# A change to a kernel

A Trainium2 kernel in raw Bass. Each change is traced through the code before it is run; then its result is given, and at the end why.

## The inputs

From the reference program:

~~~python
D_MODEL = 1024
BATCH = 1
SEQ = 128
DEPTH = 2
DEC_BATCH = 1
DEC_SEQ = 256
PAST_LEN = 128
GRID_W = 64
N_MIXERS = 2
N_A_LAYERS = (DEPTH + 1) // 2
N_B_LAYERS = DEPTH // 2
A_HEAD_DIM = 64
A_HEADS = D_MODEL // A_HEAD_DIM
A_KV_HEADS = 4
B_HEAD_DIM = 64
B_HEADS = D_MODEL // (2 * B_HEAD_DIM)
N_EXPERTS = 16
N_GROUPS = 4
EXPERTS_PER_GROUP = N_EXPERTS // N_GROUPS
TOP_K = 2
D_EXPERT = 512
N_MOD = 6
ROPE_THETA = 10000.0
Q_BLOCK = 128
EPS = 1e-6
kernel_name = 'hybrid_diffusion_gqa_diffattn_grouped_moe_step'
_drawn_inputs = setup_inputs
def setup_inputs(seed: int = 0) -> dict:
    key = jax.random.key(seed)
    ks = jax.random.split(key, 32)
    f32 = jnp.float32
    nrm = lambda k, shape, s: jax.random.normal(k, shape, f32) * s
    D = D_MODEL
    return {
        'x_prompt': nrm(ks[0], (BATCH, SEQ, D), 1.0),
        'x_sample': nrm(ks[1], (DEC_BATCH, DEC_SEQ, D), 1.0),
        'cache_k_a': nrm(ks[2], (DEC_BATCH, N_A_LAYERS, PAST_LEN, A_KV_HEADS, A_HEAD_DIM), 1.0),
        'cache_v_a': nrm(ks[3], (DEC_BATCH, N_A_LAYERS, PAST_LEN, A_KV_HEADS, A_HEAD_DIM), 1.0),
        'cache_k_b': nrm(ks[4], (DEC_BATCH, N_B_LAYERS, PAST_LEN, B_HEADS, 2, B_HEAD_DIM), 1.0),
        'cache_v_b': nrm(ks[5], (DEC_BATCH, N_B_LAYERS, PAST_LEN, B_HEADS, 2 * B_HEAD_DIM), 1.0),
        'c': nrm(ks[6], (DEC_BATCH, D), 1.0),
        'c_ctx': nrm(ks[7], (D,), 1.0),
        'w_mod': nrm(ks[8], (DEPTH, D, N_MOD * D), 0.5 * D ** -0.5),
        'b_mod': nrm(ks[9], (DEPTH, N_MOD * D), 0.02),
        'g_attn': 1.0 + nrm(ks[10], (DEPTH, D), 0.02),
        'g_ffn': 1.0 + nrm(ks[11], (DEPTH, D), 0.02),
        'w_qkv_a': nrm(ks[12], (N_A_LAYERS, D, (A_HEADS + 2 * A_KV_HEADS) * A_HEAD_DIM), D ** -0.5),
        'w_o_a': nrm(ks[13], (N_A_LAYERS, A_HEADS * A_HEAD_DIM, D), (A_HEADS * A_HEAD_DIM) ** -0.5),
        'g_q_a': 1.0 + nrm(ks[14], (N_A_LAYERS, A_HEAD_DIM), 0.02),
        'g_k_a': 1.0 + nrm(ks[15], (N_A_LAYERS, A_HEAD_DIM), 0.02),
        'w_qkv_b': nrm(ks[16], (N_B_LAYERS, D, 3 * D), D ** -0.5),
        'w_o_b': nrm(ks[17], (N_B_LAYERS, D, D), D ** -0.5),
        'lam_q1': nrm(ks[18], (N_B_LAYERS, B_HEAD_DIM), 0.1),
        'lam_k1': nrm(ks[19], (N_B_LAYERS, B_HEAD_DIM), 0.1),
        'lam_q2': nrm(ks[20], (N_B_LAYERS, B_HEAD_DIM), 0.1),
        'lam_k2': nrm(ks[21], (N_B_LAYERS, B_HEAD_DIM), 0.1),
        'g_sub_b': 1.0 + nrm(ks[22], (N_B_LAYERS, 2 * B_HEAD_DIM), 0.02),
        'w_router': nrm(ks[23], (D, N_EXPERTS), D ** -0.5),
        'b_router': nrm(ks[24], (N_EXPERTS,), 0.01),
        'w_gate': nrm(ks[25], (DEPTH, N_EXPERTS, D, D_EXPERT), D ** -0.5),
        'w_up': nrm(ks[26], (DEPTH, N_EXPERTS, D, D_EXPERT), D ** -0.5),
        'w_down': nrm(ks[27], (DEPTH, N_EXPERTS, D_EXPERT, D), D_EXPERT ** -0.5),
        'g_final': 1.0 + nrm(ks[28], (D,), 0.02),
    }
def setup_inputs(seed=0):
    import zlib
    import numpy as np
    out = dict(_drawn_inputs(seed))
    spreads = {}
    factors = {'g_attn': 2.943,
     'g_q_a': 8.0,
     'g_k_a': 3.014,
     'lam_q2': 2.893,
     'lam_k2': 2.685,
     'g_sub_b': 25.651,
     'g_final': 7.495,
     'cache_k_a': 8.0,
     'cache_v_a': 8.0,
     'cache_k_b': 8.0,
     'cache_v_b': 8.0}
    for name, (base, spread) in spreads.items():
        noise = np.random.default_rng([zlib.crc32(name.encode()), seed]).standard_normal(out[name].shape)
        drawn = base * np.exp(spread * noise) if base else spread * noise
        out[name] = __import__('jax').numpy.asarray(drawn.astype(out[name].dtype))
    for name, factor in factors.items():
        out[name] = (out[name] * factor).astype(out[name].dtype)
    return out
~~~

## The kernel

This version passes the check below. Parts that the changes do not touch are left out, as marked.

~~~python
from contextlib import ExitStack
import numpy as np
import concourse.bass as bass
from concourse import mybir
F32 = mybir.dt.float32
I32 = mybir.dt.int32
ALU = mybir.AluOpType
ACT = mybir.ActivationFunctionType
X = mybir.AxisListType.X
P = 128
D = 1024
NT = 3
KC = D // P
# ... lines 14 to 16 left out
CAP = 64
# ... lines 18 to 26 left out
C_ID, C_UP, C_ONE = 0, 128, 256
C_COS, C_SIN = 384, 512
C_REVE, C_REVG, C_THR, C_IOTA = 640, 656, 660, 665
C_TOK = C_IOTA + CAP
# ... lines 31 to 34 left out
C_QK = C_B + 2 * 2 * 8
C_SUB = C_QK + 2 * 64
C_LAM = C_SUB + P
C_WR = C_LAM
# ... lines 39 to 43 left out
C_N = C_WIDE + E
RANK_AT = [0, 1, 2] + [3 + r for r in (9, 5, 3, 6, 0, 7, 2, 8, 1, 10, 4, 11, 12)]
def chunks(w):
    d, n = w.shape[-2:]
    w = w.reshape(w.shape[:-2] + (P, d // P, n // 512, 512))
    return np.ascontiguousarray(np.moveaxis(w, -2, -4)).reshape(w.shape[:-4] + (n // 512, P, d // P * 512))
def chunks_kp(w):
    d, n = w.shape[-2:]
    w = w.reshape(w.shape[:-2] + (d // P, P, n // 512, 512))
    return np.ascontiguousarray(np.moveaxis(np.moveaxis(w, -4, -3), -2, -4)).reshape(w.shape[:-4] + (n // 512, P, d // P * 512))
def params(i):
    c = shape_constants()
    def cols(v):
        return np.moveaxis(v.reshape(v.shape[:-1] + (8, P)), -1, 0).reshape(P, -1)
# ... lines 58 to 64 stand in the diff
    c[:, C_B2:C_BEFORE] = cols(i["b_mod"].reshape(2, N_MOD, D)[:, 3:5])
    return c
def shape_constants():
    c = np.zeros((P, C_N), np.float32)
    c[:, C_ID:C_ID + P] = np.eye(P)
# ... lines 70 to 89 left out
def hybrid_step_kernel(nc, t_):
    with ExitStack() as ctx:
# ... lines 92 to 94 left out
        def S(name):
            if name not in sems:
                sems[name] = ctx.enter_context(nc.semaphore(name))
            return sems[name]
# ... lines 99 to 113 left out
        def at(name, l, n):
            if name.endswith("_more"):
                return tile_sem(name, l), n
            return S(name), n + (FIRST[name] if l == 1 else 0)
# ... lines 118 to 123 left out
        gate_ffn = sb("gate_ffn", [P, 2, D])
        cf = sb("cf", [P, C_N])
        modsb = sb("modsb", [P, 12, P])
        cs = sb("cs", [P, KC, 32])
        cvec = sb("cvec", [P, 2, KC])
        colp = sb("colp", [P, 2, 2, KC])
        a1 = sb("a1", [P, 2, KC])
        rope_qk = sb("rope_qk", [P, 2, 2, 2, 64])
        small = sb("small", [P, 16])
        ss = sb("ss", [P, 64])
        rs = sb("rs", [P, 64])
        nm = sb("nm", [P, 2, 2])
        sm = sb("sm", [P, 4, 2])
        rsm = sb("rsm", [P, 4, 2])
        work = sb("work", [P, 19520])
# ... lines 139 to 142 left out
        rkm = sb("rkm", [P, E * NT])
        rkq = sb("rkq", [P, E * NT])
        rkx = sb("rkx", [P, NT])
        PS = ctx.enter_context(nc.psum_tensor("PS", [P, 8, 512], F32))
# ... lines 147 to 153 stand in the diff
        bcol2 = cf[:, C_B2:C_BEFORE].rearrange("p (l m k) -> p l m k", l=2, m=2)
        w2 = modsb[:, 4:6, :].rearrange("p v (k e) -> p v k e", k=KC)
        shifted = modsb[:, 6:8, :].rearrange("p v (k e) -> p v k e", k=KC)
        colp2 = modsb[:, 8, 0:32].rearrange("p (v m k) -> p v m k", v=2, m=2)
        a2 = modsb[:, 8, 32:48].rearrange("p (v k) -> p v k", v=2)
        cbc = modsb[:, 8, 48:80].rearrange("p (v e) -> p v e", v=2)
        ident = cf[:, C_ID:C_ID + P]
        upper = cf[:, C_UP:C_UP + P]
        ones = cf[:, C_ONE:C_ONE + P]
        W_R1, W_R2, W_R3, W_V, W_KT, W_P, W_SQ = 0, 3072, 6144, 9216, 13312, 17408, 18944
        r1 = work[:, W_R1:W_R1 + 3072]
        r2 = work[:, W_R2:W_R2 + 3072]
        r3 = work[:, W_R3:W_R3 + 3072]
        hT = r1.rearrange("p (k n) -> p k n", k=KC)
        qT = r1.rearrange("p (k n) -> p k n", k=KC)
# ... lines 169 to 171 left out
        oT = r3.rearrange("p (k n) -> p k n", k=KC)
        v = work[:, W_V:W_V + 4096].rearrange("p (t n) -> p t n", t=4)
        kc = gate_bc[:, 0, :]
        kT = work[:, W_KT:W_KT + 4096].rearrange("p (k n) -> p k n", k=KC)
        pr_ = work[:, W_P:W_P + 1536].rearrange("p (i m n) -> p i m n", i=2, m=2)
        gate_flat = gate_bc[:].rearrange("p a b -> p (a b)")
# ... lines 178 to 184 stand in the diff
        hperm = r1.rearrange("p (t n) -> p t n", t=NT)
        gbc = work[:, W_V:W_V + 1024]
        junk = [work[:, W_R2 + 1024 * t:W_R2 + 1024 * (t + 1)] for t in range(NT)]
        hTr = work[:, W_V + 1024:W_V + 3072].rearrange("p (i b n) -> p i b n", i=2, b=2)
        sbc = work[:, W_KT:W_KT + 4096].rearrange("p (v m n) -> p v m n", v=2, m=2)
        W_E, W_S = 3072, 3072 + 3 * SLOT
        xTp = gate_flat[:, 0:1024].rearrange("p (k n) -> p k n", k=KC)
        sg = gate_flat[:, 1024:1536].rearrange("p (b n) -> p b n", b=2)
        hE = gate_flat[:, 1536:2048].rearrange("p (b n) -> p b n", b=2)
        xTx = work[:, W_S:W_S + 512].rearrange("p (k n) -> p k n", k=KC)
        hTt = work[:, W_S + 512:W_S + 1024].rearrange("p (b c n) -> p b c n", b=2, c=2)
        ys = work[:, W_S + 1024:W_S + 2560].rearrange("p (b n) -> p b n", b=3)
        hotp = work[:, W_S + 2560:W_S + 2944].rearrange("p (t n) -> p t n", t=NT)
        hot1 = modsb[:, 4:7, :]
        hotx = work[:, W_S + 2944:W_S + 3136].rearrange("p (t n) -> p t n", t=NT)
        wE = [ring[:, 0:3, :], ring[:, 3:6, :], work[:, W_E:W_S].rearrange("p (m n) -> p m n", m=3)]
        yk = [ring[:, 4 + k, 0:3072].rearrange("p (t n) -> p t n", t=NT) for k in range(2)]
        wT = [xTx.rearrange("p k n -> p (k n)")[:, 0:NT * P], modsb[:].rearrange("p a b -> p (a b)")[:, D:D + NT * P]]
        JOIN = (2, 4, 6)
        gate_join = work[:, W_S + 3136:W_S + 4160].rearrange("p (v n) -> p v n", v=2)
# ... lines 205 to 235 left out
        jobs, _ = plan()
        uses = [0] * (3 * DEEP)
        place = {}
# ... lines 239 to 252 left out
        def mod_nth(l, j):
            return {1: 2, 2: 1}.get(j, j) if l == 0 else j
# ... lines 255 to 260 left out
        def _(sp):
            freed = [None] * NSLOT
            def load(kind, l, j):
                s, _ = place[(kind, l, j)]
# ... lines 265 to 267 left out
                src = {"mod": t_["w_mod"][l], "qkv": wqkv[l], "wo": wo[l]}[kind]
                if (kind, l, j) == ("qkv", 0, 0):
                    sp.dma_start(ring[:, s, 0:2048], src[j][:, 0:2048]).then_inc(w_ready[s], 16)
                    return
                sp.dma_start(ring[:, s, :], src[j]).then_inc(w_ready[s], 16)
            def part(l, i, m, half, before, e=None):
                w = (t_["w_gate"], t_["w_up"], t_["w_down"])[m]
                src = w[l, i:i + 1] if e is None else w[l, bass.ds(e, 1)]
                sp.wait_ge(*before)
                slot = 3 * (i % DEEP) + m
                to, sem = wE[i % DEEP][:, m, 2048 * half:2048 * (half + 1)], (w_second if half else w_ready)[slot]
                sp.dma_start(to, src.rearrange("a p n -> (a p) n")[:, 2048 * half:2048 * (half + 1)]).then_inc(sem, 16)
# ... lines 280 to 307 left out
            for lo, hi in ((C_ID, C_UP), (C_G, C_QK)):
                sp.dma_start(cf[:, lo:hi], t_["params"][:, lo:hi]).then_inc(S("ld_par"), 16)
            for kind, l, j, _s in jobs:
                load(kind, l, j)
                if (kind, l, j) == ("qkv", 0, 0):
                    for lo, hi in ((C_UP, C_G), (C_QK, C_N)):
                        sp.dma_start(cf[:, lo:hi], t_["params"][:, lo:hi]).then_inc(S("ld_rest"), 16)
# ... lines 315 to 327 left out
        def _(pool):
# ... lines 329 to 334 left out
            def mod_store(l):
                pool.wait_ge(S("mod_bias"), 64)
                pool.wait_ge(*at("mod_sb", l, 12))
# ... lines 338 to 340 left out
            def row_bc(dst, l, vec, m, sem):
                pool.dma_start(dst, bc(mod_d[l, vec, m * D:(m + 1) * D])).then_inc(S(sem), 16)
# ... lines 343 to 401 left out
            pool.dma_start(y_d[(E - 2) * CAP:].rearrange("r n -> (r n)").rearrange("(p c n) -> p c n", p=P, n=512),
                           zero.unsqueeze(1).to_broadcast([P, XT + 2, 512])).then_inc(S("y_cleared"), 16)
# ... lines 404 to 416 left out
            for t in range(NT):
                pool.wait_ge(S("y_ready"), t + 1)
                dst = t_["y_prompt"] if t == 0 else t_["y_sample"][P * (t - 1):P * t, :]
                pool.dma_start(dst, yk[0][:, t, :]).then_inc(S("y_out"), 16)
            pool.wait_ge(S("y_out"), 16 * NT)
        steps = [(t, pr) for t in range(NT) for pr in range(8)]
# ... lines 423 to 430 stand in the diff
            return [0] if t == 0 else [1, 2, 3]
        def kcols(t):
            return slice(0, P) if t == 0 else slice(P, 4 * P)
        QK_BANK = (1, 3, 5, 6)
# ... lines 435 to 443 left out
            return out
        @block.tensor
        def _(pe):
            def slot_ready(kind, l, j):
# ... lines 448 to 464 stand in the diff
                    pe.wait_ge(S("cols_ready"), 1)
                for j in js:
                    tr = pe.transpose(PS[:, bank, P * j:P * (j + 1)], modsb[:, j, :], ident)
                tr.then_inc(S("cols_turned"), 1)
            def norm_transposes(l, t):
                pe.wait_ge(*at("xn_ready", l, t + 1))
                for half in range(2):
                    g = 2 * t + half
                    for c in range(4):
                        tr = pe.transpose(PS[:, g, P * c:P * (c + 1)], xn[:, t, P * (4 * half + c):P * (4 * half + c + 1)], ident)
                    tr.then_inc(S("xn_turned"), 1)
            def first_projection():
                s = slot_ready("qkv", 0, 0)
                for half in range(2):
                    if half:
                        pe.wait_ge(w_second[s], 16)
                    for t in range(NT):
                        pe.wait_ge(*at("hT_act" if half else "hT_dve", 0, t + 1))
                        for k in range(4 * half, 4 * half + 4):
                            if t == 2 and k == 2:
                                turn_cols(0, 6, (1, 3))
                            mm = pe.matmul(PS[:, 2 * t, :], hT[:, k, P * t:P * (t + 1)], ring[:, s, 512 * k:512 * (k + 1)],
                                           start=(k == 0), stop=(k == KC - 1))
                        if half:
                            mm.then_inc(S("qkv_done"), 1)
# ... lines 490 to 495 left out
            def add_rows(l, t):
                pe.wait_ge(*at("r_ready", l, t + 1))
                for g in range(2):
                    mm = pe.matmul(PS[:, JOIN[t] + g, :], ident, yk[0][:, t, 512 * g:512 * (g + 1)], start=False, stop=t > 0)
                if t:
                    mm.then_inc(S("joined"), 1)
            def project(l, kind, nslots, lhs, ready, within=None, first=0):
                for j in range(first, nslots):
                    s = slot_ready(kind, l, j)
                    for t in range(NT):
# ... lines 506 to 510 left out
                        for k in range(KC):
                            if within:
                                within(j, t, k)
                            mm = pe.matmul(PS[:, 2 * t, :], lhs[:, k, P * t:P * (t + 1)], ring[:, s, 512 * k:512 * (k + 1)],
                                           start=(k == 0), stop=(k == KC - 1))
                        mm.then_inc(S(f"{kind}_done"), 1)
# ... lines 517 to 530 left out
            def qk_transposes(l):
# ... lines 532 to 534 left out
                for n, (what, b, a, cnt) in enumerate(qk_groups(l)):
# ... lines 536 to 543 left out
                    for c in range(cnt):
                        i = a + c
                        if what == "k":
                            src = kc[:, P * i:P * (i + 1)] if b == 3 else k_[:, b, P * i:P * (i + 1)]
                        else:
                            src = q[:, b, P * i:P * (i + 1)]
                        tr = pe.transpose(PS[:, QK_BANK[n % 4], P * c:P * (c + 1)], src, ident)
                    tr.then_inc(S("qk_turned"), 1)
            def scores(l, i):
                t, pr = steps[i]
                nk = P * len(blocks_of(t))
# ... lines 555 to 561 left out
                for m in range(2):
                    mm = pe.matmul(PS[:, 2 * (i % 2) + m, 0:nk], qT[64 * m:64 * m + 64, pr, P * t:P * (t + 1)],
                                   kT[64 * m:64 * m + 64, pr // 4 if l == 0 else pr, kcols(t)], start=True, stop=True)
                mm.then_inc(S("s_done"), 1)
            def turn_p(l, i):
                t, pr = steps[i]
# ... lines 568 to 573 left out
                for m in range(2 if l == 0 else 1):
                    for c in range(len(blocks_of(t))):
                        tr = pe.transpose(PS[:, pT_bank(l, i, m), P * c:P * (c + 1)], pr_[:, i % 2, m, P * c:P * (c + 1)], ident)
                tr.then_inc(S("p_turned"), 1)
            def times_v(l, i):
                t, pr = steps[i]
# ... lines 580 to 583 left out
                if i or l:
                    pe.wait_ge(*at("o_copied", l, i))
                for m in range(2 if l == 0 else 1):
                    for c, b in enumerate(bl):
                        if l == 0:
                            g = 2 * (pr // 4) + m
                            out, vals = PS[:, 6, 64 * m:64 * m + 64], v[:, b, 64 * g:64 * g + 64]
                        else:
                            out, vals = PS[:, 6, 0:P], v[:, b, P * pr:P * (pr + 1)]
                        mm = pe.matmul(out, ptt[:, i % 2, m, P * c:P * (c + 1)], vals, start=(c == 0), stop=(c == len(bl) - 1))
# ... lines 594 to 606 stand in the diff
                for g in (2 * t, 2 * t + 1):
# ... lines 608 to 614 stand in the diff
                    for u in ((0, 1), (), (2,))[t]:
                        o_transposes(l, u)
                    pe.wait_ge(*at("oT_dve", l, t + 1))
# ... lines 618 to 624 stand in the diff
            def sum_shifts(l):
                pe.wait_ge(S("cols_ready"), 3 * l + 3)
                pe.matmul(PS[:, 7, 0:256], ones, shifted.rearrange("p v k e -> p (v k e)"),
                          start=True, stop=True).then_inc(S("cols_turned"), 1)
            def x_turn(l, t, sides):
                B = (1, 3) if t % 2 == 0 else (5, 7)
                for half in sides:
                    pe.wait_ge(*at("x_attn", l, NT * half + t + 1))
                    if t == 1 and half:
                        pe.wait_ge(S("cols_ready"), 3 * l + 4)
                    if t == 2:
                        pe.wait_ge(*at("hr_dve" if half else "hr_act", l, 1))
                    for c in range(4):
                        tr = pe.transpose(PS[:, B[half], P * c:P * (c + 1)],
                                          x[:, t, P * (4 * half + c):P * (4 * half + c + 1)], ident)
                    tr.then_inc(S("hr_turned"), 1)
            def logits(l, t, sides=(0, 1)):
                if t == 0:
                    pe.wait_ge(S("cols_ready"), 3 * l + 3)
                for half in sides:
                    pe.wait_ge(*at("hr_dve" if half else "hr_act", l, t + 1))
                    for k in range(4 * half, 4 * half + 4):
                        mm = pe.matmul(PS[:, 6, E * t:E * (t + 1)], hTr[:, t % 2, half, P * (k % 4):P * (k % 4 + 1)],
                                       w2[:, min(t, 1), k, :], start=(k == 0), stop=(k == KC - 1))
                    if half:
                        mm.then_inc(S("logits"), 1)
# ... lines 651 to 664 left out
            def ranks(l):
# ... lines 666 to 669 left out
                for t in range(NT):
                    mm = pe.matmul(PS[:, 4, 0:16], ones, R(16 * t, 16), start=(t == 0), stop=(t == NT - 1))
                mm.then_inc(S("ranks"), 1)
            def experts(l):
# ... lines 674 to 677 left out
                def pick_first():
                    pe.wait_ge(*at("one_hot_main", l, 1))
                    pe.wait_ge(*at("h_ready", l, NT))
                    for k in range(KC):
                        for t in range(NT):
                            mm = pe.matmul(PS[:, 0 if k < 4 else 6, P * (k % 4):P * (k % 4 + 1)], hperm[:, t, P * k:P * (k + 1)],
                                           hotp[:, t, :], start=(t == 0), stop=(t == NT - 1))
                        if k % 4 == 3:
                            mm.then_inc(S("pick_one"), 1)
                def index_pair(pair):
# ... lines 688 to 691 left out
                    for t in range(NT):
                        mm = pe.matmul(PS[:, 6, 0:1], hot[:, t, :], cf[:, C_TOK + t:C_TOK + t + 1],
                                       start=(t == 0), stop=(t == NT - 1))
                    mm.then_inc(S("idx_main"), 1)
                def turn_pair(pair):
                    pe.wait_ge(*at("idx_ready", l, pair))
                    pe.wait_ge(*at("x_rows", l, 16 * pair))
                    for k in range(KC):
                        tr = pe.transpose(PS[:, 0 if k < 4 else 6, P * (k % 4):P * (k % 4 + 1)], xrow[:, P * k:P * (k + 1)], ident)
                    tr.then_inc(S("x_picked_main"), 1)
                def pick_further(e, nth):
                    pe.wait_ge(*at("one_hot_more", l, nth + e))
                    for t in range(NT):
                        for g in range(2):
                            mm = pe.matmul(PS[CAP * g:CAP * (g + 1), 4, :], hotx[:, t, :], hperm[:, t, 512 * g:512 * (g + 1)],
                                           start=(t == 0), stop=(t == NT - 1))
                    mm.then_inc(tile_sem("x_picked_more", l), 1)
                def turn_further(nth):
                    pe.wait_ge(*at("x_row_more", l, nth))
                    for c in range(4):
                        tr = pe.transpose(PS[:, 4, P * c:P * (c + 1)], xro[:, P * c:P * (c + 1)], ident)
                    tr.then_inc(tile_sem("x_turned_more", l), 1)
# ... lines 714 to 719 left out
                def gate_up(b, e, nth, between=None):
# ... lines 721 to 725 left out
                    for k in range(KC):
# ... lines 727 to 738 left out
                        if k == 3 and not b:
                            mm.then_inc(S("gu_half"), 1)
                    mm.then_inc(tile_sem(f"gu_{tag(b)}", l), 1)
                def turn_w():
# ... lines 743 to 748 left out
                    mm.then_inc(S("w_turned"), 1)
                def join(i):
                    pe.wait_ge(*at("wT_ready", l, 1))
                    for t in range(NT):
# ... lines 753 to 758 left out
                        if i == 1 and t == 0:
                            mm.then_inc(S("joined"), 1)
# ... lines 761 to 865 left out
        def _(dve):
            chain = [0]
            def link(ins):
                chain[0] += 1
                ins.then_inc(S("dve_chain"), 1)
                dve.wait_ge(S("dve_chain"), chain[0])
            def done(ins, sem, n):
                sem = S(sem) if isinstance(sem, str) else sem
                ins.then_inc(sem, 1)
                dve.wait_ge(sem, n)
            roots = [0]
            def rstd(n, inv_n, o=0):
                roots[0] += 1
                dve.tensor_scalar(rs[:, o:o + n], ss[:, o:o + n], inv_n, EPS, ALU.mult, ALU.add).then_inc(S("var_ready"), 1)
# ... lines 880 to 883 left out
            def norm_attn(l, t):
# ... lines 885 to 887 left out
                dve.tensor_scalar(xn[:, t, :], src, rs[:, t:t + 1], None, ALU.mult).then_inc(S("xn_ready"), 1)
            def cols(l, bank, js):
# ... lines 890 to 895 left out
                for vec in range(2):
                    ins = dve.tensor_tensor(colp[:, vec, :, :].rearrange("p m (j g) -> p m j g", j=2)[:, :, j0:j1, :],
# ... lines 898 to 901 left out
                for vec in range(2):
                    ins = dve.scalar_tensor_tensor(a1[:, vec, ks], colp[:, vec, 1, ks], 1.0, gcol[:, l, ks], ALU.add, ALU.mult)
# ... lines 904 to 911 left out
            def rope_tables():
                link(dve.tensor_scalar(gqk[:, 0, :], gqk[:, 0, :], 0.125, None, ALU.mult))
                for w in range(2):
                    for t in range(2):
# ... lines 916 to 919 left out
                        o4 = rope_qk[:, w, 1, t, :].rearrange("p (r f d) -> p r f d", r=2, f=2)
                        for f in range(2):
                            ins = dve.tensor_tensor(o4[:, :, f, :], s4[:, :, f, :], g4[:, :, 1 - f, :], ALU.mult)
# ... lines 923 to 925 left out
            def rope(dst, nh, cos, sin, end=link):
# ... lines 927 to 931 left out
                for rc in range(2):
                    for f in range(2):
                        sn = sin[:, 32 * rc + 16 * f:32 * rc + 16 * f + 16]
                        ins = dve.tensor_tensor(t5[:, rc::2, f, :], s5[:, rc::2, 1 - f, :],
# ... lines 936 to 963 left out
            def evac_group(l, n, what, b, a, cnt, copy):
                src = PS[:, QK_BANK[n % 4], 0:P * cnt].rearrange("p (c n) -> p c n", c=cnt)
                dst = (kT if what == "k" else qT)[:, a:a + cnt, P * b:P * (b + 1)]
                return copy(dst, src)
# ... lines 968 to 972 left out
            def row_max(l, i):
                t, pr = steps[i]
                nk = P * len(blocks_of(t))
                dve.wait_ge(*at("s_done", l, i + 1))
                dve.tensor_reduce(nm[:, i % 2, :], PS[:, 2 * (i % 2):2 * (i % 2) + 2, 0:nk], X, ALU.max,
                                  negate=True).then_inc(S("nm_ready"), 1)
            def after_exp(l, i):
                t, pr = steps[i]
                nk = P * len(blocks_of(t))
                r = rsm[:, i % 4, :]
                dve.wait_ge(*at("p_ready", l, i + 1))
                if l == 0:
                    if i >= 4:
                        dve.wait_ge(S("o_copied"), i - 3)
# ... lines 987 to 994 stand in the diff
                t, pr = steps[i]
                nk = P * len(blocks_of(t))
                dve.wait_ge(*at("p_turned", 0, i + 1))
                if i >= 2:
                    dve.wait_ge(*at("o_done", 0, i - 1))
                dve.tensor_copy(ptt[:, i % 2, 0, 0:nk], PS[:, 4, 0:nk]).then_inc(S("pT_dve"), 1)
            def take_o(l, i):
                t, pr = steps[i]
                dve.wait_ge(*at("o_done", l, i + 1))
                if l == 0:
                    dst = q[:, t, :].rearrange("p (m f d) -> p m f d", m=2, f=2)[:, pr // 4, :, 64 * (pr % 4):64 * (pr % 4) + 64]
                    src = PS[:, 6, 0:P].rearrange("p (f d) -> p f d", f=2)
                    dve.wait_ge(S("rsm_ready"), i + 1)
# ... lines 1008 to 1028 stand in the diff
                    if i < n:
                        row_max(l, i)
                    if l == 0 and 2 <= i < n + 2:
                        take_pT(i - 2)
                    if 1 <= i <= n:
# ... lines 1034 to 1051 stand in the diff
                    dve.wait_ge(S("x_kept"), NT)
                for j in range(2):
                    if j == 1:
                        ffn_cols(l)
                        dve.wait_ge(*at("ld_rows", l, 80))
                        for vec in range(2):
                            ins = dve.scalar_tensor_tensor(sbc[:, vec, 1, :], sbc[:, vec, 1, :], 1.0, gbc, ALU.add, ALU.mult)
                        link(ins)
                    for t in range(NT):
                        n = NT * j + t
                        dve.wait_ge(*at("wo_done", l, n + 1))
                        done(dve.tensor_tensor(tmp2[:, 0:512], PS[:, 2 * t, :], gate_bc[:, min(t, 1), 512 * j:512 * (j + 1)],
                                               ALU.mult), *at("wo_copied", l, n + 1))
                        done(dve.tensor_tensor(x[:, t, 512 * j:512 * (j + 1)], x[:, t, 512 * j:512 * (j + 1)], tmp2[:, 0:512],
# ... lines 1066 to 1070 left out
            def ffn_cols(l):
# ... lines 1072 to 1074 left out
                for vec in range(2):
                    ins = dve.tensor_tensor(colp2[:, vec, :, :].rearrange("p m (j g) -> p m j g", j=2),
# ... lines 1077 to 1079 left out
                for vec in range(2):
                    ins = dve.scalar_tensor_tensor(a2[:, vec, :], colp2[:, vec, 1, :], 1.0, gcol2[:, l, :], ALU.add, ALU.mult)
                link(ins)
                for vec in range(2):
                    for dst, by in ((w2, a2[:, vec, :]), (shifted, colp2[:, vec, 0, :])):
                        ins = dve.tensor_tensor(dst[:, vec], wr, by.unsqueeze(2).to_broadcast([P, KC, E]), ALU.mult)
# ... lines 1086 to 1114 left out
            def route(l):
# ... lines 1116 to 1127 left out
                for t in range(NT):
                    ins = dve.scalar_tensor_tensor(sg_[:, E * t:E * (t + 1)], PS[:, 6, E * t:E * (t + 1)], rs[:, t:t + 1],
# ... lines 1130 to 1159 left out
                for k, o in enumerate((oh1, oh2)):
                    ins = dve.scalar_tensor_tensor(t3(o, 12), place4, float(k), inside, ALU.is_equal, ALU.mult)
# ... lines 1162 to 1242 left out
            def experts(l):
# ... lines 1244 to 1290 left out
                def next_further(e):
# ... lines 1292 to 1295 left out
                    one_hot(hotx.unsqueeze(1), rkx[:].unsqueeze(1)).then_inc(tile_sem("one_hot_more", l), 1)
# ... lines 1297 to 1340 left out
                for e in range(2, E):
# ... lines 1342 to 1344 left out
                    if e == 4:
# ... lines 1346 to 1348 left out
                        for vec in range(2):
                            for g in range(2):
                                side = slice(CAP * g, CAP * (g + 1))
# ... lines 1352 to 1394 left out
            dve.tensor_scalar(gsub, gsub, 1.0 - lam0, None, ALU.mult).then_inc(S("lam_dots"), 1)
            dve.wait_ge(S("lam_exp"), 1)
            link(dve.tensor_tensor(small[:, 4:5], small[:, 3:4], small[:, 2:3], ALU.subtract))
            link(dve.tensor_scalar(small[:, 4:5], small[:, 4:5], -lam0, None, ALU.add))
# ... lines 1399 to 1402 left out
            oT_even(0, range(NT))
# ... lines 1404 to 1412 left out
            weighted(0, 2)
            hT_even(1, 1)
            norm_attn(1, 2)
            hT_even(1, 2)
# ... lines 1417 to 1426 stand in the diff
            experts(1)
            weighted(1, 0)
            keep_gated(1, 1)
            weighted(1, 1)
# ... lines 1431 to 1434 left out
        def _(act):
            def square(tag, dst, t, src=None):
                act.activation(dst, x[:, t, :] if src is None else src, ACT.Square,
                               accum_out=ss[:, t:t + 1]).then_inc(S(f"sq_{tag}"), 1)
# ... lines 1439 to 1441 left out
            def scale_y(l, t):
                act.wait_ge(*at(f"ld_y{t}", l, 32))
                act.activation(yk[0][:, t, :], yk[0][:, t, :], ACT.Identity, scale=small[:, 8 + t:9 + t]).then_inc(S("y_scaled"), 1)
            roots = [0]
            def root(n, o=0):
                roots[0] += 1
                act.wait_ge(S("var_ready"), roots[0])
                act.activation(rs[:, o:o + n], rs[:, o:o + n], ACT.Sqrt).then_inc(S("std_ready"), 1)
            def take_mod(l, j):
                if l == 1 and j in (0, 4):
                    act.wait_ge(S("cols_turned") if j == 0 else S("mod_stored"), 2 if j == 0 else 32)
                act.wait_ge(*at("mod_ps", l, mod_nth(l, j) + 1))
                act.copy(modsb[:, j, :], PS[:, 7, 0:P]).then_inc(S("mod_sb"), 1)
            def hT_odd(l, ts):
                act.wait_ge(S("a1_ready"), l + 2)
                for t in ts:
# ... lines 1458 to 1460 left out
                    for c in range(4):
                        ins = act.activation(hT[:, 4 + c, P * t:P * (t + 1)], PS[:, g, P * c:P * (c + 1)], ACT.Identity,
                                             scale=a1[:, vec, 4 + c:5 + c], bias=colp[:, vec, 0, 4 + c:5 + c])
                    ins.then_inc(S("hT_act"), 1)
            def take_qkv(l, js):
                for j in js:
                    for t in range(NT):
                        act.wait_ge(*at("qkv_done", l, NT * j + t + 1))
                        src = PS[:, 2 * t, :]
# ... lines 1470 to 1482 left out
            def square_heads(name, src, nh, o, copied):
                act.wait_ge(S("qkv_copied"), copied)
                for t in range(NT):
                    n = nh * 64
                    act.activation(sqb[:, o + n * t:o + n * (t + 1)], src[:, t, 0:n], ACT.Square).then_inc(S(name), 1)
            def qk_odd(l):
                for n, (what, b, a, cnt) in enumerate(qk_groups(l)):
                    if n % 2 == 1:
                        act.wait_ge(*at("qk_turned", l, n + 1))
                        src = PS[:, QK_BANK[n % 4], 0:P * cnt].rearrange("p (c n) -> p c n", c=cnt)
                        act.copy((kT if what == "k" else qT)[:, a:a + cnt, P * b:P * (b + 1)], src).then_inc(S("qkT_act"), 1)
            def exps(l, i):
                t, pr = steps[i]
                nk = P * len(blocks_of(t))
# ... lines 1497 to 1501 left out
                for m in range(2):
                    ins = act.activation(pr_[:, i % 2, m, 0:nk], PS[:, 2 * (i % 2) + m, 0:nk], ACT.Exp,
                                         bias=nm[:, i % 2, m:m + 1], accum_out=sm[:, i % 4, m:m + 1])
                ins.then_inc(S("p_ready"), 1)
            def take_pT(l, i):
                t, pr = steps[i]
                nk = P * len(blocks_of(t))
                m = 1 if l == 0 else 0
                act.wait_ge(*at("p_turned", l, i + 1))
# ... lines 1511 to 1550 stand in the diff
                    act.wait_ge(*at("logits", l, 1))
                act.copy(hTr[:, t % 2, 0, :], PS[:, 1 if t % 2 == 0 else 5, :]).then_inc(S("hr_act"), 1)
            def route(l):
                for t in range(NT):
                    if t == 2:
                        turned_x(l, t)
                    act.wait_ge(*at("x_attn", l, NT + t + 1))
                    act.activation(junk[t], x[:, t, :], ACT.Square, accum_out=ss[:, t:t + 1]).then_inc(S("sq_ffn"), 1)
# ... lines 1559 to 1563 left out
            def experts(l):
                for half in range(2):
                    act.wait_ge(*at("pick_one", l, half + 1))
                    act.copy(xTp[:, 4 * half:4 * half + 4, :],
                             PS[:, 6 if half else 0, :].rearrange("p (k n) -> p k n", k=4)).then_inc(S("xT_one"), 1)
# ... lines 1569 to 1574 left out
                act.copy(ss[0:1, 20:21], cf[0:1, 0:1]).then_inc(S("y_main"), 1)
                act.copy(ss[0:1, 21:22], cf[0:1, 0:1]).then_inc(tile_sem("y_more", l), 1)
                act.copy(ss[0:1, 22:23], cf[0:1, 0:1]).then_inc(tile_sem("y_stored_more", l), HALVES)
# ... lines 1578 to 1583 left out
                def take_y(b, buf, nth, c, sem):
                    act.wait_ge(*at(f"down_{tag(b)}", l, nth))
                    act.activation(ys[:, buf, :], PS[:, 4 * b + 3, :], ACT.Copy).then_inc(tile_sem(f"y_{tag(b)}", l), 1)
# ... lines 1587 to 1624 left out
                act.copy(ss[0:1, 23:24], cf[0:1, 0:1]).then_inc(S("more_stored"), 1)
# ... lines 1626 to 1631 left out
            act.activation(cs[:, :, 0:2], cvec[:].rearrange("p v k -> p k v"), ACT.Silu).then_inc(S("cs_ready"), 1)
# ... lines 1633 to 1635 left out
            for j in (0, 2, 1, 3):
                take_mod(0, j)
            hT_odd(0, range(NT))
            act.wait_ge(S("lam_dots"), 1)
            act.activation(small[:, 2:4], small[:, 0:2], ACT.Exp).then_inc(S("lam_exp"), 1)
            for l in range(2):
                if l == 0:
# ... lines 1643 to 1646 left out
                    square_heads("k_squared", k_, 4, 3072, 9)
                    root(12)
                    for slot in MOD_BEFORE:
                        take_mod(*slot)
                else:
# ... lines 1652 to 1661 stand in the diff
                    for t in range(NT):
                        act.wait_ge(*at("joined", 0, t + 1))
                        square("attn", k_[:, t, :], t, summed(t))
                        if t == 1:
                            scale_y(0, 2)
                        act.wait_ge(*at("xn_ready", 1, t + 1))
                        act.copy(x[:, t, :], summed(t)).then_inc(S("x_kept"), 1)
# ... lines 1669 to 1673 left out
_INS = ['x_prompt', 'x_sample', 'cache_k_a', 'cache_v_a', 'cache_k_b', 'cache_v_b', 'c', 'c_ctx', 'w_mod', 'b_mod',
        'g_attn', 'g_ffn', 'w_qkv_a', 'w_o_a', 'g_q_a', 'g_k_a', 'w_qkv_b', 'w_o_b', 'lam_q1', 'lam_k1', 'lam_q2',
        'lam_k2', 'g_sub_b', 'w_router', 'b_router', 'w_gate', 'w_up', 'w_down', 'g_final']
_OUTS = [("y_prompt", (128, 1024)), ("y_sample", (256, 1024)), ("state_k0", (128, 256)), ("state_v0", (128, 256)),
         ("state_k1", (128, 1024)), ("state_v1", (128, 1024))]
def kernel(**inputs):
    import concourse.bacc as _bacc
    from concourse.bass_utils import run_bass_kernel_spmd as _run
# ... lines 1682 to 1689 stand in the diff
    laid["cond"] = np.ascontiguousarray(np.concatenate([given["c_ctx"].reshape(P, KC), given["c"][0].reshape(P, KC)], 1))
    laid["params"] = params(given)
    laid["lam"] = np.tile(np.concatenate([given[f"lam_{n}"][0] for n in ("q1", "k1", "q2", "k2")]), (P, 1))
    gone = ("c", "c_ctx", "g_attn", "g_q_a", "g_k_a", "g_sub_b", "lam_q1", "lam_k1", "lam_q2", "lam_k2", "w_router", "b_router")
    for name, a in [(n, laid.get(n, given[n])) for n in _INS if n not in gone] + [(n, laid[n]) for n in ("cond", "params", "lam")]:
# ... lines 1695 to 1700 left out
    y_p, y_s, k_a, v_a, k_b, v_b = (r.results[0][f"out_{n}_dram"] for n, _ in _OUTS)
    return (y_p.reshape(1, 128, 1024), y_s.reshape(1, 256, 1024), k_a.reshape(1, 1, 128, 4, 64),
            v_a.reshape(1, 1, 128, 4, 64), k_b.reshape(1, 1, 128, 8, 2, 64), v_b.reshape(1, 1, 128, 8, 128))
~~~

## The check

Each version is built for the chip and then run in the instruction-level simulator with its race detector on. The run must end, and the outputs must be finite and agree with the reference within bounds. A version can fail by a data race, a semaphore race, a deadlock, NaN or inf, wrong values, a read of memory that it has not written, or a refusal by the build. The simulator fills memory that was never written with NaN and refuses most reads of bytes that still belong to an earlier tile.

## Change 1, to the kernel above

~~~diff
--- before.py
+++ after.py
@@ -58,7 +58,7 @@
     c[:, C_G:C_B] = cols(i["g_attn"])
     c[:, C_B:C_QK] = cols(i["b_mod"].reshape(2, N_MOD, D)[:, 0:2])
     c[:, C_QK:C_SUB] = np.concatenate([i["g_q_a"][0], i["g_k_a"][0]])
-    c[:, C_SUB:C_LAM] = i["g_sub_b"][0]
+    c[:, C_SUB:C_LAM] = i["g_sub_b"][0][:, None]
     c[:, C_WR:C_BR] = np.moveaxis(i["w_router"].reshape(8, P, E), 0, 1).reshape(P, 8 * E)
     c[:, C_BR:C_G2] = i["b_router"]
     c[:, C_G2:C_B2] = cols(i["g_ffn"])
@@ -147,7 +147,7 @@
         gcol = cf[:, C_G:C_B].rearrange("p (l k) -> p l k", l=2)
         bcol = cf[:, C_B:C_QK].rearrange("p (l m k) -> p l m k", l=2, m=2)
         gqk = cf[:, C_QK:C_SUB].rearrange("p (w d) -> p w d", w=2)
-        gsub = cf[:, C_SUB:C_LAM]
+        gsub = cf[:, C_SUB:C_SUB + 1]
         wr = cf[:, C_WR:C_BR].rearrange("p (k e) -> p k e", k=KC)
         br = cf[:, C_BR:C_G2]
         gcol2 = cf[:, C_G2:C_B2].rearrange("p (l k) -> p l k", l=2)
@@ -178,7 +178,6 @@
         ptt = gate_flat[:, 0:1536].rearrange("p (i m n) -> p i m n", i=2, m=2)
         zero = gate_flat[:, 1536:2048]
         lamv = gate_bc[:, 1, 0:256].rearrange("p (a b) -> p a b", a=4)
-        sqo = work[:, W_SQ:W_SQ + 2 * P].rearrange("p (a b) -> p a b", a=2)
         sqb = work[:, W_KT:W_KT + 4096]
         tmp1 = work[:, W_P:W_P + 1024]
         tmp2 = work[:, W_P + 1024:W_P + 2048]
@@ -423,8 +422,13 @@
         MOD_BEFORE = [(0, 4), (0, 5), (0, 6)]
         MOD_WITHIN = ({i: slot for i, slot in zip(range(0, 26, 3), [(0, j) for j in range(7, 12)] + [(1, j) for j in range(4)])},
                       {i: (1, j) for i, j in zip(range(1, 24, 3), range(4, 12))})
-        SUB_AT = 19
-        SUB_HEADS = {20: (0, 3), 21: (3, 6), 22: (6, 8), 23: (8, 10), 24: (10, 12), 25: (12, 14), 26: (14, 16)}
+        SUB_AT = 20
+        SUB_HALVES = {21: 0, 22: 1, 23: 2, 24: 3}
+        def half_heads(n):
+            t, h = n // 2, n % 2
+            return t, slice(512 * h, 512 * (h + 1)), slice(4 * n, 4 * n + 4)
+        def squares(n):
+            return gate_ffn[:, n // 2 % 2, 512 * (n % 2):512 * (n % 2 + 1)]
         def pT_bank(l, i, m):
             return 4 + m if l == 0 else 4 + i % 2
         def blocks_of(t):
@@ -448,17 +452,20 @@
                 s, u = place[(kind, l, j)]
                 pe.wait_ge(w_ready[s], 16 * (u + 1))
                 return s
-            def mod_slot(l, j):
-                s = slot_ready("mod", l, j)
-                if l == 0 and j == 0:
-                    pe.wait_ge(S("cs_ready"), 1)
-                if j or l:
-                    pe.wait_ge(*at("mod_sb", l, mod_nth(l, j)))
-                for k in range(KC):
+            def mod_slot(l, j, parts=range(4)):
+                s, _ = place[("mod", l, j)]
+                if 0 in parts:
+                    slot_ready("mod", l, j)
+                    if l == 0 and j == 0:
+                        pe.wait_ge(S("cs_ready"), 1)
+                    if j or l:
+                        pe.wait_ge(*at("mod_sb", l, mod_nth(l, j)))
+                for k in (2 * part + i for part in parts for i in range(2)):
                     for g in range(4):
                         mm = pe.matmul(PS[32 * g:32 * g + 32, 7, 0:P], cs[:, k, :],
                                        ring[:, s, 512 * k + P * g:512 * k + P * (g + 1)], start=(k == 0), stop=(k == KC - 1))
-                mm.then_inc(S("mod_ps"), 1)
+                if 3 in parts:
+                    mm.then_inc(S("mod_ps"), 1)
             def turn_cols(l, bank, js=range(4)):
                 pe.wait_ge(*at("mod_sb", l, mod_nth(l, js[-1]) + 1))
                 if l == 0 and 1 in js:
@@ -594,13 +601,17 @@
                 mm.then_inc(S("o_done"), 1)
             def attention(l):
                 n = len(steps)
+                def mod_part(i, side):
+                    for at_step, part in ((i, side), (i - 1, 2 + side)):
+                        if at_step in MOD_WITHIN[l]:
+                            mod_slot(*MOD_WITHIN[l][at_step], (part,))
                 for i in range(n + 3):
                     if i < n:
                         scores(l, i)
+                    mod_part(i, 0)
                     if 2 <= i < n + 2:
                         turn_p(l, i - 2)
-                    if i in MOD_WITHIN[l]:
-                        mod_slot(*MOD_WITHIN[l][i])
+                    mod_part(i, 1)
                     if i >= 3:
                         times_v(l, i - 3)
             def o_transposes(l, t):
@@ -608,7 +619,8 @@
                     half = g % 2
                     pe.wait_ge(*(at("o_copied", 0, 8 * (t + 1)) if l == 0 else (S("o_ready"), t + 1)))
                     for c in range(4):
-                        tr = pe.transpose(PS[:, g, P * c:P * (c + 1)], q[:, t, 4 * half + c::KC], ident)
+                        a = 4 * half + c
+                        tr = pe.transpose(PS[:, g, P * c:P * (c + 1)], q[:, t, P * a:P * (a + 1)] if l else q[:, t, a::KC], ident)
                     tr.then_inc(S("o_turned"), 1)
             def oT_ready(l):
                 def f(t):
@@ -618,7 +630,7 @@
                     pe.wait_ge(*at("oT_act", l, t + 1))
                 return f
             def turn_ffn(l):
-                pe.wait_ge(*at("mod_sb", l, 12))
+                pe.wait_ge(*(at("mod_sb", 1, 12) if l else at("mod_sb", 1, 4)))
                 for i in range(4):
                     tr = pe.transpose(PS[:, 7, P * i:P * (i + 1)], modsb[:, 6 + i, :], ident)
                 tr.then_inc(S("cols_turned"), 1)
@@ -987,8 +999,7 @@
                     dve.reciprocal(r, sm[:, i % 4, :]).then_inc(S("rsm_ready"), 1)
                     return
                 link(dve.reciprocal(r, sm[:, i % 4, :]))
-                dve.tensor_tensor(r[:, 1:2], r[:, 1:2], small[:, 4:5], ALU.mult)
-                link(dve.tensor_scalar(pr_[:, i % 2, 0, 0:nk], pr_[:, i % 2, 0, 0:nk], r[:, 0:1], None, ALU.mult))
+                link(dve.tensor_scalar(r[:, 1:2], r[:, 1:2], small[:, 4:5], sm[:, i % 4, 0:1], ALU.mult, ALU.mult))
                 dve.scalar_tensor_tensor(pr_[:, i % 2, 0, 0:nk], pr_[:, i % 2, 1, 0:nk], r[:, 1:2],
                                          pr_[:, i % 2, 0, 0:nk], ALU.mult, ALU.add).then_inc(S("a_ready"), 1)
             def take_pT(i):
@@ -1008,21 +1019,24 @@
                     dve.tensor_tensor(dst, src, rsm[:, i % 4, :].unsqueeze(2).to_broadcast([P, 2, 64]),
                                       ALU.mult).then_inc(S("o_copied"), 1)
                 else:
-                    dve.tensor_copy(q[:, t, P * pr:P * (pr + 1)], PS[:, 6, 0:P]).then_inc(S("o_copied"), 1)
+                    dve.tensor_scalar(q[:, t, P * pr:P * (pr + 1)], PS[:, 6, 0:P], rsm[:, i % 4, 0:1], None,
+                                      ALU.mult).then_inc(S("o_copied"), 1)
+            def sub_sum(n):
+                dve.wait_ge(S("o_squared"), n + 1)
+                done(dve.tensor_reduce(ss[:, half_heads(n)[2]], squares(n).rearrange("p (h d) -> p h d", h=4), X, ALU.add),
+                     "o_summed", n + 1)
             def sub_var(o, n):
-                dve.wait_ge(S("o_squared"), o + n)
                 roots[0] += 1
                 dve.tensor_scalar(rs[:, o:o + n], ss[:, o:o + n], 1.0 / P, EPS, ALU.mult, ALU.add).then_inc(S("var_ready"), 1)
             def sub_rstd(o, n):
                 dve.wait_ge(S("std_ready"), roots[0])
                 link(dve.reciprocal(rs[:, o:o + n], rs[:, o:o + n]))
-            def sub_scale(lo, hi):
-                for n in range(lo, hi):
-                    t, h = n // 8, n % 8
-                    ins = dve.scalar_tensor_tensor(q[:, t, P * h:P * (h + 1)], q[:, t, P * h:P * (h + 1)],
-                                                   rs[:, n:n + 1], gsub, ALU.mult, ALU.mult)
-                    if h == 7:
-                        done(ins, "o_ready", t + 1)
+            def sub_scale(n):
+                t, half, heads = half_heads(n)
+                o4 = q[:, t, half].rearrange("p (h d) -> p h d", h=4)
+                ins = dve.tensor_tensor(o4, o4, rs[:, heads].unsqueeze(2).to_broadcast([P, 4, P]), ALU.mult)
+                if n % 2:
+                    done(ins, "o_ready", t + 1)
             def attention(l):
                 n = len(steps)
                 for i in range(n + 3):
@@ -1034,18 +1048,23 @@
                         after_exp(l, i - 1)
                     if i >= 3:
                         take_o(l, i - 3)
+                    if l == 1 and i >= 8 and i % 4 == 0:
+                        sub_sum(i // 4 - 2)
                     if l == 1 and i == SUB_AT:
                         sub_var(0, 16)
                     if l == 1 and i == SUB_AT + 1:
                         sub_rstd(0, 16)
-                    if l == 1 and i in SUB_HEADS:
-                        sub_scale(*SUB_HEADS[i])
+                    if l == 1 and i in SUB_HALVES:
+                        sub_scale(SUB_HALVES[i])
             def oT_even(l, ts):
                 dve.wait_ge(*at("state_out", l, 32))
                 for g in (2 * t for t in ts):
                     dve.wait_ge(*at("o_turned", l, g + 1))
-                    dve.tensor_copy(oT[:, 0:4, P * (g // 2):P * (g // 2 + 1)],
-                                    PS[:, g, :].rearrange("p (c n) -> p c n", c=4)).then_inc(S("oT_dve"), 1)
+                    dst, src = oT[:, 0:4, P * (g // 2):P * (g // 2 + 1)], PS[:, g, :].rearrange("p (c n) -> p c n", c=4)
+                    if l:
+                        dve.tensor_scalar(dst, src, gsub, None, ALU.mult).then_inc(S("oT_dve"), 1)
+                    else:
+                        dve.tensor_copy(dst, src).then_inc(S("oT_dve"), 1)
             def attn_to_ffn(l):
                 dve.wait_ge(*at("ld_gate_attn", l, 32))
                 if l == 1:
@@ -1417,10 +1436,13 @@
             qk_norm_rope(1)
             qk_even(1)
             attention(1)
-            oT_even(1, (0, 1))
+            sub_sum(5)
             sub_var(16, 8)
+            oT_even(1, (0,))
             sub_rstd(16, 8)
-            sub_scale(16, 24)
+            oT_even(1, (1,))
+            sub_scale(4)
+            sub_scale(5)
             oT_even(1, (2,))
             attn_to_ffn(1)
             route(1)
@@ -1511,40 +1533,36 @@
                 if i >= 2:
                     act.wait_ge(*at("o_done", l, i - 1))
                 act.copy(ptt[:, i % 2, m, 0:nk], PS[:, pT_bank(l, i, m), 0:nk]).then_inc(S("pT_act"), 1)
-            def square_o(i):
-                t, pr = steps[i]
-                act.wait_ge(*at("o_copied", 1, i + 1))
-                if i >= 2:
-                    act.wait_ge(S("o_squared"), i - 1)
-                act.activation(sqo[:, i % 2, :], q[:, t, P * pr:P * (pr + 1)], ACT.Square,
-                               accum_out=ss[:, 8 * t + pr:8 * t + pr + 1]).then_inc(S("o_squared"), 1)
+            def square_o(n):
+                t, half, heads = half_heads(n)
+                act.wait_ge(*at("o_copied", 1, heads.stop))
+                if n >= 4:
+                    act.wait_ge(S("o_summed"), n - 3)
+                act.activation(squares(n), q[:, t, half], ACT.Square).then_inc(S("o_squared"), 1)
             def attention(l):
                 n = len(steps)
-                squared = 0
                 for i in range(n + 3):
                     if 2 <= i < n + 2:
                         take_pT(l, i - 2)
                     if i < n:
                         exps(l, i)
-                    if i in MOD_WITHIN[l]:
-                        take_mod(*MOD_WITHIN[l][i])
+                    if i - 1 in MOD_WITHIN[l]:
+                        take_mod(*MOD_WITHIN[l][i - 1])
+                    if l == 1 and i >= 7 and i % 4 == 3:
+                        square_o(i // 4 - 1)
                     if l == 1 and i == SUB_AT:
-                        while squared < 16:
-                            square_o(squared)
-                            squared += 1
                         root(16)
-                    elif l == 1 and i >= 4 and squared < i - 3:
-                        square_o(squared)
-                        squared += 1
                 if l == 1:
-                    for i in range(squared, n):
-                        square_o(i)
+                    square_o(5)
             def oT_odd(l, ts):
                 act.wait_ge(*at("state_out", l, 32))
                 for g in (2 * t + 1 for t in ts):
                     act.wait_ge(*at("o_turned", l, g + 1))
-                    act.copy(oT[:, 4:8, P * (g // 2):P * (g // 2 + 1)],
-                             PS[:, g, :].rearrange("p (c n) -> p c n", c=4)).then_inc(S("oT_act"), 1)
+                    dst, src = oT[:, 4:8, P * (g // 2):P * (g // 2 + 1)], PS[:, g, :].rearrange("p (c n) -> p c n", c=4)
+                    if l:
+                        act.activation(dst, src, ACT.Copy, scale=gsub).then_inc(S("oT_act"), 1)
+                    else:
+                        act.copy(dst, src).then_inc(S("oT_act"), 1)
             def turned_x(l, t):
                 act.wait_ge(*at("hr_turned", l, 2 * t + 1))
                 if t == 2:
@@ -1652,10 +1670,10 @@
                     take_qkv(1, range(6))
                 qk_odd(l)
                 attention(l)
-                oT_odd(l, (0, 1))
+                oT_odd(l, (0,))
                 if l == 1:
                     root(8, 16)
-                oT_odd(l, (2,))
+                oT_odd(l, (1, 2))
                 route(l)
                 experts(l)
                 if l == 0:
@@ -1682,8 +1700,8 @@
     nc = _bacc.Bacc("TRN2", target_bir_lowering=False, num_devices=1, dynamic_dma_scratch_size=8192)
     arrays, tensors = {}, {}
     given = {n: np.ascontiguousarray(inputs[n]) for n in _INS}
-    laid = {n: chunks(given[n]) for n in ("w_mod", "w_o_a", "w_o_b")}
-    laid |= {n: chunks_kp(given[n]) for n in ("w_qkv_a", "w_qkv_b")}
+    laid = {n: chunks(given[n]) for n in ("w_mod", "w_o_a")}
+    laid |= {n: chunks_kp(given[n]) for n in ("w_qkv_a", "w_qkv_b", "w_o_b")}
     for n in ("w_gate", "w_up", "w_down"):
         w = given[n]
         laid[n] = np.ascontiguousarray(np.moveaxis(w.reshape(w.shape[:2] + (-1, P, w.shape[-1])), 2, 3)).reshape(w.shape[:2] + (P, SLOT))
~~~

### Trace

1. Hunks in order.
- `params`: `C_SUB:C_LAM` filled per partition. `gsub` becomes `[P,1]`; `sqo` goes.
- Tables: `SUB_AT` 20, `SUB_HALVES`, `half_heads`, and `squares(n)` in `gate_ffn`.
- `mod_slot`: split into four parts over bank 7; `attention` on PE places them through `mod_part`.
- `o_transposes`: contiguous columns for l=1. `turn_ffn`: other `mod_sb` count.
- DVE: `after_exp`, `take_o`, `sub_sum`, `sub_var`, `sub_scale`, loop, `oT_even`, tail order.
- ACT: `square_o` by half, `take_mod` a step later, `oT_odd`, tail order.
- Host: `w_o_b` laid by `chunks_kp`.

2. Layout of `w_o_b`. `chunks` maps row p*8+k to partition p, chunk k; `chunks_kp` maps row k*128+p. For l=1, `q[:, t, P * a:P * (a + 1)]` transposed puts column a*128+p on partition p, chunk a, which is the `chunks_kp` row. Layer 0 keeps `a::KC` with `chunks`. Both layouts have the same final shape. Partition p is then dimension p of head a, and `i["g_sub_b"][0][:, None]` gives `g_sub_b[p]` on that partition, broadcasting (128,1) into (128,128). The scale by `1.0 - lam0` still acts on that column. The match holds.

3. Arithmetic of `after_exp`. With s0, s1 the sums, r = (1/s0, 1/s1) and `r[:, 1:2]` becomes c·s0/s1, where c = `small[:, 4:5]`. The blend is p0 + p1·c·s0/s1, and `take_o` multiplies by `rsm[:, i % 4, 0:1]` = 1/s0, giving p0/s0 + c·p1/s1 as before. Both pointer scalars are fp32, as the Trainium skill's Vector page asks of two scalars in one instruction (one dtype). Both producers are inside `link`, so the dependent reads wait.

4. Does `rsm` get overwritten before `take_o` has read it? Layer 0 has an explicit `dve.wait_ge(S("o_copied"), i - 3)`; layer 1 has none. Take i=8: the reciprocal into slot 0 comes at DVE step 9, and `take_o(4)` read slot 0 at step 7. At step 8, `take_o(5)` waits `o_done` 6, from `times_v(5)`, which itself waits `o_copied` 5, that is, the end of `take_o(4)`. So the reader has completed through PE before step 9. For `sm`, `exps(12)` needs `nm_ready` from `row_max(12)`, after the linked read at step 9. Both are ordered.

5. Split accumulation in bank 7. Layer 1, slot at 1: part 0 at step 1 before `turn_p`, part 1 after it, part 2 at step 2, part 3 at step 2 after `turn_p(0)`. That is k = 0,1 / 2,3 / 4,5 / 6,7, with `start` at k=0, `stop` at 7 and `mod_ps` incremented only with part 3. Matmuls between go to banks 0 to 6. The Trainium skill's PSUM page makes `first_mm` clear only its own bank, so nothing clears bank 7 midway. Slots are three steps apart, so groups never overlap; the last are 24→25 in layer 0 and 22→23 in layer 1, inside `range(27)`. `MOD_BEFORE` uses all parts, the old order.

6. Can PE and ACT wait on each other here? At step s+1 ACT does `take_pT(s-1)`, `exps(s+1)`, then `take_mod`. PE reaches part 3 after `scores(s+1)` and `turn_p(s-1)`, none of which needs that `take_mod`. Part 0 of the next slot at s+3 waits a take already issued at s+2 in layer terms (ACT step s+1). No cycle forms.

7. `turn_ffn(0)` writes bank 7, which `take_mod(1,3)` reads at ACT step 25. Its new wait, `at("mod_sb", 1, 4)`, covers exactly that fourth copy. For layer 1 the twelfth copy is waited. Rows 6 to 9 for layer 0 were written earlier and are not touched by (1,0..3).

8. Squares and sums. ACT: n = 0,1,2,3,4 at i = 7,11,15,19,23, n=5 after the loop. Waits `o_copied` 4,8,…,24. For n=0, `take_o(3)` is at DVE step 6. DVE `sub_sum` at 8,12,16,20,24, then 5. Buffers: n=4 reuses n=0's bytes and waits `o_summed` 1; n=5 reuses n=1's and waits 2. At step 20 `sub_sum(3)` precedes `sub_var(0, 16)`, covering `ss` 0..15. ACT's `root(16)` at 20 comes after `exps(20)`, whose `nm_ready` is from the start of DVE step 20. `sub_rstd` at 21 then gets it. No cycle.

9. `sub_scale` writes `q` in place. For n=3 at step 24, ACT's read of that half ended before `o_squared` 4, taken at step 20; the `take_o` writes ended before that square. `o_ready` rises at n=1,3,5 to 1,2,3, matching `o_transposes`' t+1. The even half's instruction precedes it on DVE.

10. Tail. DVE: `sub_sum(5)`, `sub_var(16, 8)`, `oT_even` t=0, `sub_rstd`, t=1, two scales, t=2. ACT: square 5, t=0, `root(8, 16)`, t=1,2. PE turns t=0,1 first with `o_ready` 1 and 2 already raised in the loop; t=2 waits 3, which DVE reaches after `o_turned` 3. `joined`-side code is untouched. The chain ends.

11. New operands. `tensor_scalar` from PSUM with an SBUF `[P,1]` scalar is legal on Vector. `act.activation(dst, src, ACT.Copy, scale=gsub)` uses a pointer scale; the Trainium skill's ScalarE page lists scale as an immediate or a `[128,1]` pointer. `gsub` was written before `lam_dots`, which ACT waited for.

12. Is `gate_ffn` free in layer 1's attention? Layer 0's use ends with `weighted(0, 2)` on DVE, ahead of layer 1's attention, and ACT's `o_copied` waits follow from DVE work after it. The reload for layer 1 depends on `mod_store(1)`, whose `mod_sb` 12 comes only at ACT step 23, while squares 4 and 5 run at 23 and later. The load's own waits are in left-out Pool lines, so its order against `sub_sum(5)` is not shown. No printed line places it early.

13. Weighing. The arithmetic, counts, bank 7 grouping and slot reuse all close. The riskiest new access is `squares(n)` in `gate_ffn`: reuse among squares is closed by `act.wait_ge(S("o_summed"), n - 3)`, and against the reload only unseen lines decide. A pass is the forecast, with a data race on that buffer as the remaining possibility.

Verdict before the run: it passes the check (chance of passing: 73 in 100).

### Result

The version passed the check. It also gave the right result on a Trainium2 chip.

## Why change 1 passed

A near version failed with a data race:

~~~text
PsumBankConflict: PSUM bank conflict (core 0): PE WRITE(PS) and the earlier Activation READ(PS) both use PSUM bank 7, partitions 0-31, and nothing orders them: the earlier instruction is Activation instruction #133 and engine PE is only synchronized with Activation instructions through #132.
Prior Instruction I-11183 : ACT TensorCopy wait:S[mod_ps]>=16 out=[dt.float32@modsb_set+384:[[1536, 128], [1, 128]]] in=[dt.float32@PS_set+3584:[[4096, 128], [1, 128]]]  update:S[mod_sb]++1
[cut]
~~~

From that version to this one:

~~~diff
--- before.py
+++ after.py
@@ -631,5 +631,5 @@
                 return f
             def turn_ffn(l):
-                pe.wait_ge(*at("mod_sb", l, 12))
+                pe.wait_ge(*(at("mod_sb", 1, 12) if l else at("mod_sb", 1, 4)))
                 for i in range(4):
                     tr = pe.transpose(PS[:, 7, P * i:P * (i + 1)], modsb[:, 6 + i, :], ident)
~~~

The risky place is bank 7 at the end of layer 0's attention. In `MOD_WITHIN[0]` the last slot is `(1, 3)` at step 24. Its matmuls now finish at PE step 25 (`mod_part`), and ACT copies the bank with `take_mod(*MOD_WITHIN[l][i - 1])`, also at step 25, after `take_pT` of step 23. `turn_ffn(0)` then writes bank 7.

The line that holds is `at("mod_sb", 1, 4)`: the fourth layer-1 copy, which is that one. In the near version `turn_ffn` waited `at("mod_sb", l, 12)`, met by layer 0's own twelve copies. Its message names ACT reading bank 7 after `S[mod_ps]>=16` (12 + 4) into `modsb_set+384` (row 3), and says PE is synchronized only through instruction #132, one short of #133.

The kernel before the change had the same count of 12 but copied at step 24, before the `take_pT` of step 25. PE's wait on that transpose copy, in left-out lines, likely carried the order. Moving the copy one step later lost it.

The rule comes from the message and the Trainium skill's PSUM page: two engines in one bank and quadrant must be ordered.

The trace in hindsight. Step 7 decided it: it tied `turn_ffn(0)` to the copy at ACT step 25 and to `at("mod_sb", 1, 4)`, though it did not say what had protected the old code.

False: step 5, "part 0 at step 1 before `turn_p`, part 1 after it"; at i=1 no `turn_p` runs, since it needs `2 <= i`. False: step 6, "a take already issued at s+2"; `take_mod` for slot s is at ACT step s+1. Neither changes the finding.

Step 12 rested on left-out Pool lines for the reload of `gate_ffn`; the simulator pass settles that doubt for the checker, and the right chip result shows no harm in that run.

To carry over. When an engine's evacuation of a PSUM bank is moved later, check that each later writer of that bank waits for the last evacuation's own count or still has another wait that covers it, not only an earlier count that another wait used to cover.
